# A change to a kernel

A Trainium2 kernel in raw Bass for eight cores. Each change is traced through the code before it is run; then its result is given, and at the end why.

## The inputs

From the reference program:

~~~python
D_MODEL = 1024
BATCH = 16
SEQ = 4096
DEPTH = 2
MOBA_HEADS = 8
MOBA_HEAD_DIM = D_MODEL // 16
MOBA_WIDTH = MOBA_HEADS * MOBA_HEAD_DIM
MOBA_BLOCK = 256
MOBA_TOP_BLOCKS = 3
MOBA_QUERY_BLOCK = 128
ROPE_THETA = 500000.0
ROPE_DIM = MOBA_HEAD_DIM // 4
GLA_HEADS = 4
GLA_KEY_DIM = D_MODEL // 8
GLA_VAL_DIM = D_MODEL // 8
GLA_K_WIDTH = GLA_HEADS * GLA_KEY_DIM
GLA_V_WIDTH = GLA_HEADS * GLA_VAL_DIM
GLA_GATE_RANK = 16
GLA_GATE_TAU = 16.0
GLA_CHUNK = 64
N_BRANCHES = 2
IN_SPLITS = (MOBA_WIDTH, MOBA_WIDTH, MOBA_WIDTH, GLA_K_WIDTH, GLA_K_WIDTH, GLA_V_WIDTH, GLA_V_WIDTH, GLA_GATE_RANK, D_MODEL, D_MODEL)
IN_COLS = 3 * MOBA_WIDTH + 2 * GLA_K_WIDTH + 2 * GLA_V_WIDTH + GLA_GATE_RANK + N_BRANCHES * D_MODEL
FFN_DIM = 7 * D_MODEL // 2
N_EXPERTS = 8
TOP_K = 2
EXPERT_DIM = 7 * D_MODEL // 2
MOE_TOKEN_BLOCK = 1024
N_DENSE_LAYERS = (DEPTH + 1) // 2
N_MOE_LAYERS = DEPTH // 2
DEEPNORM_ALPHA = (2 * DEPTH) ** 0.25
DEEPNORM_BETA = (8 * DEPTH) ** -0.25
def setup_inputs(seed: int = 0) -> dict:
    key = jax.random.key(seed)
    ks = jax.random.split(key, 20)
    def nrm(k, shape, scale):
        return jax.random.normal(k, shape, jnp.float32) * scale
    return {
        "x": nrm(ks[0], (BATCH, SEQ, D_MODEL), 1.0),
        "w_in": nrm(ks[1], (DEPTH, D_MODEL, IN_COLS), D_MODEL ** -0.5),
        "w_gla_gate_up": nrm(ks[2], (DEPTH, GLA_GATE_RANK, GLA_K_WIDTH), GLA_GATE_RANK ** -0.5),
        "b_gla_gate": nrm(ks[3], (DEPTH, GLA_K_WIDTH), 0.1),
        "gla_norm_g": 1.0 + nrm(ks[4], (DEPTH, GLA_V_WIDTH), 0.02),
        "w_branch_a": nrm(ks[5], (DEPTH, MOBA_WIDTH, D_MODEL), MOBA_WIDTH ** -0.5 * DEEPNORM_BETA),
        "w_branch_b": nrm(ks[6], (DEPTH, GLA_V_WIDTH, D_MODEL), GLA_V_WIDTH ** -0.5 * DEEPNORM_BETA),
        "w_out": nrm(ks[7], (DEPTH, D_MODEL, D_MODEL), D_MODEL ** -0.5 * DEEPNORM_BETA),
        "ln_mix_g": 1.0 + nrm(ks[8], (DEPTH, D_MODEL), 0.02),
        "ln_mix_b": nrm(ks[9], (DEPTH, D_MODEL), 0.02),
        "ffn_w_gate": nrm(ks[10], (N_DENSE_LAYERS, D_MODEL, FFN_DIM), D_MODEL ** -0.5),
        "ffn_w_up": nrm(ks[11], (N_DENSE_LAYERS, D_MODEL, FFN_DIM), D_MODEL ** -0.5),
        "ffn_w_down": nrm(ks[12], (N_DENSE_LAYERS, FFN_DIM, D_MODEL), FFN_DIM ** -0.5 * DEEPNORM_BETA),
        "moe_w_router": nrm(ks[13], (N_MOE_LAYERS, D_MODEL, N_EXPERTS), D_MODEL ** -0.5),
        "moe_w_gate": nrm(ks[14], (N_MOE_LAYERS, N_EXPERTS, D_MODEL, EXPERT_DIM), D_MODEL ** -0.5),
        "moe_w_up": nrm(ks[15], (N_MOE_LAYERS, N_EXPERTS, D_MODEL, EXPERT_DIM), D_MODEL ** -0.5),
        "moe_w_down": nrm(ks[16], (N_MOE_LAYERS, N_EXPERTS, EXPERT_DIM, D_MODEL), EXPERT_DIM ** -0.5 * DEEPNORM_BETA),
        "ln_ffn_g": 1.0 + nrm(ks[17], (DEPTH, D_MODEL), 0.02),
        "ln_ffn_b": nrm(ks[18], (DEPTH, D_MODEL), 0.02),
    }
~~~

## The kernel

This version passes the check below. Parts that the changes do not touch are left out, as marked.

~~~python
import math
from contextlib import ExitStack
import numpy as np
import concourse.bass as bass
import concourse.mybir as mybir
from concourse.bass_utils import run_bass_kernel_spmd
F32 = mybir.dt.float32
BF16 = mybir.dt.bfloat16
I32 = mybir.dt.int32
AF = mybir.ActivationFunctionType
ALU = mybir.AluOpType
AX = mybir.AxisListType
D = 1024
DEPTH = 2
# ... lines 15 to 17 left out
FF = 3584
NE = 8
IN_COLS = 5648
ALPHA = (2 * DEPTH) ** 0.25
LN_EPS = 1e-5
G = 512
NEG = -240000.0
BIG = 1.0e30
# ... lines 26 to 46 left out
        self.eng = eng
# ... lines 48 to 53 left out
        self.stream = None
        self.dval = 0
class Sched:
# ... lines 57 to 59 left out
        self.ops = {e: [] for e in ENGS}
# ... lines 61 to 64 left out
    def res(self, name):
        r = Res(name)
        self.all_res.append(r)
        return r
    def _newsem(self, name):
        self.nsem += 1
        return self.stack.enter_context(self.nc.semaphore(f"{name[:40]}_{self.nsem}"))
# ... lines 72 to 99 left out
    def op(self, eng, fn, reads=(), writes=()):
# ... lines 101 to 105 left out
        st = Stream(name)
        st.sem = self._newsem(name[:48])
        return st
    def dma(self, q, out, in_, reads=(), writes=(), sres=None, load=True, stream=None, fn=None):
        o = Op(q, fn if fn is not None else (lambda e: e.dma_start(out=out, in_=in_)))
        o.is_dma = True
        st = stream if stream is not None else (sres.stream_w if load else sres.stream_r)
        if stream is None and (st is None or st.count >= DMA_EPOCH or st.q != q):
            fl = self.free_streams[q]
            while fl and fl[-1].count >= DMA_EPOCH - 64:
                fl.pop()
            if fl:
                st = fl.pop()
            else:
                st = Stream(sres.name + ("_w" if load else "_r"))
                st.sem = self._newsem(st.name[:48])
                st.q = q
            self.live_streams.append(st)
            if load:
                sres.stream_w = st
            else:
                sres.stream_r = st
        st.count += 1
        o.stream = st
        o.dval = st.count * 16
        self._collect(o, reads, writes)
        self.ops[q].append(o)
        return o
# ... lines 134 to 142 left out
        for st in self.live_streams:
            self.free_streams[st.q].append(st)
        self.live_streams = []
    def emit(self, final_tokens=()):
        nc = self.nc
        esems = {}
        for e in ENGS:
            cnt = 0
            ep = 0
            for o in self.ops[e]:
# ... lines 153 to 160 left out
                if (e, ep) not in esems:
                    esems[(e, ep)] = self._newsem(f"s_{e}_{ep}")
        stats = {e: [0, 0] for e in ENGS}
        def run(e):
            def body(eng):
                known = {}
                for o in self.ops[e]:
                    need = {}
                    for t in o.deps:
                        if t.is_dma:
                            sem, val = t.stream.sem, t.dval
                        else:
                            sem, val = esems[(t.eng, t.epoch)], t.val
# ... lines 174 to 176 left out
                    for k, (sem, val) in need.items():
# ... lines 178 to 180 left out
                        eng.wait_ge(sem, val)
# ... lines 182 to 184 left out
                    if o.is_dma:
                        ins.then_inc(o.stream.sem, 16)
                    elif o.needs_inc:
                        ins.then_inc(esems[(e, o.epoch)], 1)
                if e == "pool":
                    for t in final_tokens:
                        eng.wait_ge(t.stream.sem, t.dval)
# ... lines 192 to 202 left out
def block_table():
    tab = {}
# ... lines 205 to 207 left out
        tab[key] = n
        n += 1
    for l in range(DEPTH):
        for name, _ in INP:
# ... lines 212 to 232 left out
    def __init__(self, S=4096, NSEQ=2, layers=(0, 1), do_mix=True, do_ffn=True, dbg=False, parts="AB", skip=()):
        self.S = S
        self.NSEQ = NSEQ
        self.T = S * NSEQ
# ... lines 237 to 243 left out
def build_program(cfg):
    S_, NSEQ, T = cfg.S, cfg.NSEQ, cfg.T
# ... lines 246 to 249 left out
    def din(name, shape, dt=F32):
        return nc.dram_tensor(name, list(shape), dt, kind="ExternalInput").ap()
# ... lines 252 to 263 left out
    f_d = din("ffn_w_down", [1, FF, D])
# ... lines 265 to 280 left out
    m_rT = din("moe_w_router_T", [NE, D])
    NTT = T // 128
    NGRP = (2 * T + NE * 511) // 512
# ... lines 284 to 289 left out
    tab, NBLKS = block_table()
    BASE_M = tab[("m", 0, "g", 0)]
    wsc_d = nc.dram_tensor("wsc", [BASE_M, 128, 4096], BF16, kind="Internal").ap()
    wsm = nc.dram_tensor("wsm", [NE * 21, 128, 4096], BF16, kind="Internal").ap()
# ... lines 294 to 296 left out
    wsc = _W()
    x1s = nc.dram_tensor("x1s", [T, D], F32, kind="Internal").ap()
    xs1 = nc.dram_tensor("xs1", [T, D], F32, kind="Internal").ap()
    yas = nc.dram_tensor("yas", [T // G, 128, 4, G], BF16, kind="Internal").ap()
    s2t = nc.dram_tensor("s2t", [NSLOT, 1], I32, kind="Internal").ap()
    ygs = nc.dram_tensor("ygs", [NSLOT, D], F32, kind="Internal").ap()
    y_out = nc.dram_tensor("y", [T, D], F32, kind="ExternalOutput").ap()
    dbg_t = {}
    if cfg.dbg:
        NGT = T // G
# ... lines 307 to 309 left out
    with ExitStack() as top:
        S = Sched(nc, top)
        r_wsc = [S.res(f"wsc{i}") for i in range(NBLKS)]
        r_x1s = [S.res(f"x1s{i}") for i in range(T // G)]
        r_xs1 = [S.res(f"xs1{i}") for i in range(T // G)]
        r_yas = [S.res(f"yas{i}") for i in range(T // G)]
        final_tokens = []
        r_dbg = S.res("dbg")
        pre = {"st": None, "ops": []}
        def pre_begin(name):
            pre["st"] = S.new_stream(name)
            pre["ops"] = []
        def pre_end():
            for o in pre["ops"]:
                o.dval = pre["st"].count * 16
        def conv(key, src, view):
            b = tab[key]
            if view == "c8":
                dst = wsc[b].rearrange("p (c n) -> p c n", c=8)
                s = src.rearrange("(c p) n -> p c n", p=128)
# ... lines 330 to 335 stand in the diff
            pre["ops"].append(S.dma("pool", dst, s, writes=[r_wsc[b]], sres=r_wsc[b], load=True, stream=pre["st"]))
        def prepass_layer(l):
            pre_begin(f"pre_l{l}a")
            for name, off in INP[:3]:
                conv((l, name), w_in[l][:, off:off + 512], "c8")
            pre_end()
            pre_begin(f"pre_l{l}")
            for name, off in INP[3:]:
                conv((l, name), w_in[l][:, off:off + 512], "c8")
            conv((l, "lg"), w_in[l][:, LG_OFF:LG_OFF + 16], "lg")
            conv((l, "wa"), w_ba[l], "c4")
            conv((l, "wb"), w_bb[l], "c4")
            conv((l, "wo0"), w_o[l][:, 0:512], "c8")
            conv((l, "wo1"), w_o[l][:, 512:1024], "c8")
            pre_end()
        def prepass_ffn():
            pre_begin("pre_ffn")
# ... lines 353 to 359 stand in the diff
                pre_begin(f"pre_moe{e}")
                for i in range(7):
                    conv(("m", e, "g", i), m_g[0][e][:, i * 512:(i + 1) * 512], "c8")
                    conv(("m", e, "u", i), m_u[0][e][:, i * 512:(i + 1) * 512], "c8")
                    conv(("m", e, "d", i), m_d[0][e][i * 512:(i + 1) * 512, :], "c4")
                pre_end()
        sbn = {"n": 0}
        def sb(st, name, shape, dt):
            sbn["n"] += 1
            return st.enter_context(nc.sbuf_tensor(f"{name}_{sbn['n']}", list(shape), dt))
        psb = [top.enter_context(nc.psum_tensor(f"ps{i}", [128, 512], F32)) for i in range(8)]
        r_ps = [S.res(f"ps{i}") for i in range(8)]
        identb = sb(top, "identb", [128, 128], BF16)
        r_ident = S.res("ident")
        S.dma("pool", identb[:], c_ident, writes=[r_ident], sres=r_ident)
        lgR = sb(top, "lgR", [128, T // 128, NE], F32)
        r_lgR = S.res("lgR")
        identf = sb(top, "identf", [128, 128], F32)
        r_identf = S.res("identf")
        S.dma("pool", identf[:], c_ident, writes=[r_identf], sres=r_identf)
        wring = []
        r_wring = []
        wstate = {"i": 0}
        def set_ring(st, n):
            wring[:] = [sb(st, f"wring{i}", [128, 4096], BF16) for i in range(n)]
            r_wring[:] = [S.res(f"wring{i}") for i in range(n)]
            wstate["i"] = 0
        def wload(key, view):
            i = wstate["i"] % len(wring)
            wstate["i"] += 1
            b = tab[key]
            if view == "lg":
                S.dma("sp", wring[i][:, 0:128], wsc[b][:, 0:128], reads=[r_wsc[b]], writes=[r_wring[i]], sres=r_wring[i])
            else:
                S.dma("sp", wring[i][:], wsc[b], reads=[r_wsc[b]], writes=[r_wring[i]], sres=r_wring[i])
            t = wring[i]
            if view == "c8":
                v = t[:].rearrange("p (c n) -> p c n", c=8)
            elif view == "c4":
                v = t[:].rearrange("p (c n) -> p c n", c=4)
            else:
                v = t[:, 0:128].rearrange("p (c n) -> p c n", c=8)
            return v, r_wring[i]
        def MM(out, lhsT, rhs, start, stop, R, W, **kw):
            S.op("pe", lambda e: e.matmul(out, lhsT=lhsT, rhs=rhs, start=start, stop=stop, **kw), reads=R, writes=W)
        def TR(out, in_, ident, R, W):
            S.op("pe", lambda e: e.transpose(out=out, in_=in_, identity=ident), reads=R, writes=W)
        def ACT(out, in_, func, R, W, **kw):
            S.op("act", lambda e: e.activation(out=out, in_=in_, func=func, **kw), reads=R, writes=W)
        def V(eng, meth, R, W, **kw):
            S.op(eng, lambda e: getattr(e, meth)(**kw), reads=R, writes=W)
        def layer_norm_tile(st_tiles, tin, r_tin, gb, bb, r_gbl, out, r_out, eng="dve"):
            stt, r_st = st_tiles
            V("dve", "bn_stats", [r_tin], [r_st], out=stt[:, 0:6], in_=tin[:, 0:512])
            V("dve", "bn_stats", [r_tin], [r_st], out=stt[:, 6:12], in_=tin[:, 512:1024])
            V("dve", "bn_aggr", [r_st], [r_st], out=stt[:, 12:14], in_=stt[:, 0:12])
            V("dve", "tensor_scalar_add", [r_st], [r_st], out=stt[:, 13:14], in0=stt[:, 13:14], scalar1=LN_EPS)
            ACT(stt[:, 13:14], stt[:, 13:14], AF.Sqrt, [r_st], [r_st])
            V("dve", "reciprocal", [r_st], [r_st], out=stt[:, 13:14], in_=stt[:, 13:14])
            V("dve", "tensor_scalar", [r_tin, r_st], [r_tin], out=tin[:], in0=tin[:], scalar1=stt[:, 12:13],
# ... lines 420 to 425 stand in the diff
            pst = [3, 4]
            PACCS, PTR, PMISC = (2, 5), 6, 7
            def cload(st, name, shape, dt, src, q="pool"):
                t = sb(st, name, shape, dt)
                r = S.res(name)
                S.dma(q, t[:], src, writes=[r], sres=r)
                return t, r
            with ExitStack() as st:
              if "A" in cfg.parts:
                  set_ring(st, 4)
                  cc, r_cc = cload(st, "cc", [128, NTS, 16], F32, c_cc.rearrange("(t p) k -> p t k", p=128))
                  ss, r_ss = cload(st, "ss", [128, NTS, 16], F32, c_ss.rearrange("(t p) k -> p t k", p=128))
                  cmb, r_cmb = cload(st, "cmb", [128, 4, 512], BF16, c_cmb.rearrange("c p n -> p c n"))
                  oh, r_oh = cload(st, "oh", [16, S_], BF16, c_oh)
                  onesb = sb(st, "onesb", [128, 1], BF16)
                  r_ones = S.res("onesb")
                  V("pool", "memset", [], [r_ones], ap=onesb[:], constant=1.0)
                  zerob = sb(st, "zerob", [128, 512], BF16)
# ... lines 444 to 452 left out
                  NXB = 2
                  xf = [sb(st, f"xf{i}", [128, D], F32) for i in range(NXB)]
                  r_xf = [S.res(f"xf{i}") for i in range(NXB)]
                  xb = [sb(st, f"xb{i}", [128, D], BF16) for i in range(NXB)]
                  r_xb = [S.res(f"xb{i}") for i in range(NXB)]
                  xT = sb(st, "xT", [128, 8, G], BF16)
                  r_xT = S.res("xT")
# ... lines 460 to 489 left out
                  ring = {"big": 0, "st": 0, "pt": 0, "x": 0}
                  def nbig():
                      i = pbig[ring["big"] % len(pbig)]
                      ring["big"] += 1
                      return i
                  def prelude(s, g):
                      QTb, r_QTb, BTb, r_BTb = QTs[g % 2], r_QTs[g % 2], BTs[g % 2], r_BTs[g % 2]
                      tok0 = s * S_ + g * G
                      gi = tok0 // G
                      for t in range(4):
                          i = ring["x"] % NXB
                          ring["x"] += 1
                          r0 = tok0 + t * 128
                          S.dma("sp", xf[i][:], x_src[r0:r0 + 128, :], reads=[r_xsrc[gi]], writes=[r_xf[i]], sres=r_xf[i])
                          ACT(xb[i][:], xf[i][:], AF.Copy, [r_xf[i]], [r_xb[i]])
                          ptr = psb[PTR][:].bitcast(BF16).rearrange("p (c n) -> p c n", c=8)
# ... lines 506 to 573 left out
                      for t in range(4 if "gate" not in cfg.skip else 0):
# ... lines 575 to 577 left out
                          pg = psb[PMISC][:, 128:256]
# ... lines 579 to 610 left out
                  def attend(s, g, pre):
                      QTb, r_QTb, BTb, r_BTb = QTs[g % 2], r_QTs[g % 2], BTs[g % 2], r_BTs[g % 2]
                      tok0 = s * S_ + g * G
                      gi = tok0 // G
# ... lines 615 to 638 left out
                      def emit_pv(h, c):
                          gk = c // 4
                          a_i = h % 2
                          PACC = PACCS[a_i]
                          acc = psb[PACC][:, 0:260].rearrange("p (q d) -> p q d", q=4)
# ... lines 644 to 686 left out
            with ExitStack() as st:
              if "B" in cfg.parts:
# ... lines 689 to 706 left out
                  NXB = 2
                  xf = [sb(st, f"xf_B{i}", [128, D], F32) for i in range(NXB)]
                  r_xf = [S.res(f"xf{i}") for i in range(NXB)]
                  xb = [sb(st, f"xb_B{i}", [128, D], BF16) for i in range(NXB)]
                  r_xb = [S.res(f"xb{i}") for i in range(NXB)]
                  xT = sb(st, "xT_B", [128, 8, G], BF16)
                  r_xT = S.res("xT")
# ... lines 714 to 743 left out
                  sg = sb(st, "sg_B", [128, 2, G], F32)
# ... lines 745 to 747 left out
                  tin = [sb(st, f"tin_B{i}", [128, D], F32) for i in range(2)]
                  r_tin = [S.res(f"tin{i}") for i in range(2)]
                  x1o = [sb(st, f"x1o_B{i}", [128, D], F32) for i in range(2)]
                  r_x1o = [S.res(f"x1o{i}") for i in range(2)]
                  lst = sb(st, "lst_B", [128, 16], F32)
                  r_lst = S.res("lst")
# ... lines 754 to 758 left out
                  ring = {"big": 0, "x": 0, "ln": 0}
                  pbigB = [0, 1, 2, 4, 5]
                  def nbig():
                      i = pbigB[ring["big"] % len(pbigB)]
                      ring["big"] += 1
                      return i
                  for s in range(NSEQ):
                      V("pool", "memset", [], [r_stf[0]], ap=stf[:], constant=0.0)
                      V("pool", "memset", [], [r_stb[0]], ap=stb[:], constant=0.0)
                      for g in range(NG):
                          tok0 = s * S_ + g * G
                          gi = tok0 // G
                          for t in range(4):
                              i = ring["x"] % NXB
                              ring["x"] += 1
                              r0 = tok0 + t * 128
                              S.dma("pool", xf[i][:], x_src[r0:r0 + 128, :], reads=[r_xsrc[gi]], writes=[r_xf[i]], sres=r_xf[i])
                              ACT(xb[i][:], xf[i][:], AF.Copy, [r_xf[i]], [r_xb[i]])
                              ptr = psb[PTR][:].bitcast(BF16).rearrange("p (c n) -> p c n", c=8)
# ... lines 778 to 860 left out
                          for t in range(4):
# ... lines 862 to 871 left out
                              for h in range(GH):
                                  V("dve", "tensor_scalar", [r_ps[PO], r_hn], [r_ob], out=ob[:, h * 128:(h + 1) * 128],
                                    in0=po[:, h * 128:(h + 1) * 128], scalar1=hn[:, 24 + 2 * h:25 + 2 * h], scalar2=hn[:, 32 + h:33 + h],
                                    op0=ALU.subtract, op1=ALU.mult)
                              V("dve", "tensor_tensor", [r_ob, r_gnt], [r_ob], out=ob[:], in0=ob[:], in1=gnt[:], op=ALU.mult)
                              V("dve", "tensor_tensor", [r_ob, r_rgs[t]], [r_yb], out=yb[:], in0=ob[:], in1=rgs[:, t, :], op=ALU.mult)
                              for kc in range(4):
                                  TR(ptr4[:, kc, :], yb[:, kc * 128:(kc + 1) * 128], identb[:], [r_yb, r_ident], [r_ps[PTR]])
                              V("dve", "tensor_copy", [r_ps[PTR]], [r_ybT], out=ybT[:, :, t * 128:(t + 1) * 128], in_=ptr4[:, 0:4, :])
                          wa_v, rwa = wload((l, "wa"), "c4")
                          wb_v, rwb = wload((l, "wb"), "c4")
                          for half in range(2):
                              ga_v, rga = wload((l, f"ga{half}"), "c8")
                              gb_v, rgb = wload((l, f"gb{half}"), "c8")
                              for mm_ in range(4):
                                  m = half * 4 + mm_
                                  cs = slice(mm_ * 128, (mm_ + 1) * 128)
                                  ms = slice(m * 128, (m + 1) * 128)
                                  pi = nbig()
                                  for c in range(8):
                                      MM(psb[pi][:], ga_v[:, c, cs], xT[:, c, :], c == 0, c == 7, [r_xT, rga], [r_ps[pi]])
                                  ACT(sg[:, 0, :], psb[pi][:], AF.Sigmoid, [r_ps[pi]], [r_sg[0]])
                                  pi = nbig()
                                  for c in range(4):
                                      MM(psb[pi][:], wa_v[:, c, ms], yaT[:, c, :], c == 0, c == 3, [r_yaT, rwa], [r_ps[pi]])
                                  V("dve", "tensor_tensor", [r_ps[pi], r_sg[0]], [r_sg[0]], out=sg[:, 0, :], in0=psb[pi][:], in1=sg[:, 0, :], op=ALU.mult)
                                  pi = nbig()
                                  for c in range(8):
                                      MM(psb[pi][:], gb_v[:, c, cs], xT[:, c, :], c == 0, c == 7, [r_xT, rgb], [r_ps[pi]])
                                  ACT(sg[:, 1, :], psb[pi][:], AF.Sigmoid, [r_ps[pi]], [r_sg[1]])
                                  pi = nbig()
                                  for c in range(4):
                                      MM(psb[pi][:], wb_v[:, c, ms], ybT[:, c, :], c == 0, c == 3, [r_ybT, rwb], [r_ps[pi]])
                                  V("dve", "tensor_tensor", [r_ps[pi], r_sg[1]], [r_sg[1]], out=sg[:, 1, :], in0=psb[pi][:], in1=sg[:, 1, :], op=ALU.mult)
                                  V("dve", "tensor_tensor", [r_sg[0], r_sg[1]], [r_mT], out=mT[:, m, :], in0=sg[:, 0, :], in1=sg[:, 1, :], op=ALU.add)
                          if cfg.dbg:
                              final_tokens.append(S.dma("pool", dbg_t["ybT"][gi], ybT[:], reads=[r_ybT], writes=[r_dbg], sres=r_dbg))
                              final_tokens.append(S.dma("pool", dbg_t["mT"][gi], mT[:], reads=[r_mT], writes=[r_dbg], sres=r_dbg))
                          wo_v0, rwo0 = wload((l, "wo0"), "c8")
                          wo_v1, rwo1 = wload((l, "wo1"), "c8")
                          for t in range(4):
                              i = ring["ln"] % 2
                              ring["ln"] += 1
                              r0 = tok0 + t * 128
                              S.dma("pool", tin[i][:], x_src[r0:r0 + 128, :], reads=[r_xsrc[gi]], writes=[r_tin[i]], sres=r_tin[i])
                              for half, (wv_, rw_) in enumerate(((wo_v0, rwo0), (wo_v1, rwo1))):
                                  pi = nbig()
                                  for c in range(8):
                                      MM(psb[pi][:], mT[:, c, t * 128:(t + 1) * 128], wv_[:, c, :], c == 0, c == 7, [r_mT, rw_], [r_ps[pi]])
                                  hs = slice(half * 512, (half + 1) * 512)
                                  V("dve", "scalar_tensor_tensor", [r_ps[pi], r_tin[i]], [r_tin[i]], out=tin[i][:, hs], in0=tin[i][:, hs],
                                    scalar=ALPHA, in1=psb[pi][:], op0=ALU.mult, op1=ALU.add)
                              layer_norm_tile((lst, r_lst), tin[i], r_tin[i], lnm_g, lnm_b, [r_lng, r_lnb], x1o[i][:], r_x1o[i], eng="dve")
                              if router:
                                  for e in range(NE):
                                      V("dve", "scalar_tensor_tensor", [r_x1o[i], r_wrB], [r_tin[i], r_lgR], out=tin[i][:], in0=x1o[i][:], scalar=1.0,
                                        in1=wrB[:, e, :], op0=ALU.mult, op1=ALU.mult, accum_out=lgR[:, r0 // 128, e:e + 1])
# ... lines 929 to 1076 stand in the diff
            NT = T // 128
            wsc_rows = wsm.rearrange("b p n -> (b p) n")
            moe_blk0 = [r_wsc[tab[("m", e, "g", 0)]] for e in range(NE)]
            r_s2t = S.res("s2t")
            r_s2t_parts = []
            r_yg = [S.res(f"yg{j}") for j in range(NGRP)]
            PTR, PMISC = 6, 7
            with ExitStack() as so:
                set_ring(so, 6)
                lg = sb(so, "mlg", [128, NT, 32], F32)
                r_lg = S.res("mlg")
                selm = sb(so, "selm", [128, NT, NE], F32)
                hot1 = sb(so, "hot1", [128, NT, NE], F32)
                hot2 = sb(so, "hot2", [128, NT, NE], F32)
                rankg = sb(so, "rankg", [128, NT, NE], F32)
                r_rt = S.res("route")
                cwk = sb(so, "cwk", [128, NT, 2], F32)
                r_cwk = S.res("cwk")
                run = sb(so, "runc", [128, 48], F32)
# ... lines 1096 to 1104 left out
                with ExitStack() as st:
                    if not cfg.do_mix:
                        wr = sb(st, "wr", [128, NE, D], F32)
                        r_wr = S.res("wr")
                        for e in range(NE):
                            S.dma("pool", wr[:, e, :], m_rT[e].partition_broadcast(128), writes=[r_wr], sres=r_wr)
                        xf = [sb(st, f"rxf{i}", [128, D], F32) for i in range(2)]
                        r_xf = [S.res(f"rxf{i}") for i in range(2)]
                        junk = sb(st, "rjunk", [128, D], F32)
                        r_junk = S.res("rjunk")
# ... lines 1115 to 1124 left out
                    cmp3 = sb(st, "cmp3", [128, NE, 16], F32)
                    ej = sb(st, "ej", [128, NGRP], F32)
                    widxf = sb(st, "widxf", [128, NGRP, 21], F32)
                    slotf = sb(st, "slotf", [128, NT, NE], F32)
                    stmp = sb(st, "rstmp", [128, NT, NE], F32)
# ... lines 1130 to 1136 left out
                    for i in range(NT):
                        b = i % 2
                        r0 = i * 128
# ... lines 1140 to 1146 left out
                        L = lg[:, i, 0:8]
                        m1 = lg[:, i, 8:9]
                        m2 = lg[:, i, 9:10]
                        L2 = lg[:, i, 18:26]
# ... lines 1151 to 1205 left out
                with ExitStack() as st:
# ... lines 1207 to 1210 left out
                    xT = sb(st, "exT", [128, 8, G], BF16)
                    r_xT = S.res("exT")
                    hT = sb(st, "ehT", [128, 28, G], BF16)
                    r_hT = [S.res(f"ehT{i}") for i in range(7)]
                    sgt = [sb(st, f"esgt{i}", [128, G], BF16) for i in range(2)]
                    r_sgt = [S.res(f"esgt{i}") for i in range(2)]
                    yo = [sb(st, f"eyo{i}", [128, D], F32) for i in range(4)]
                    r_yo = [S.res(f"eyo{i}") for i in range(4)]
                    ring = {"big": 0, "sg": 0}
                    pbig = [0, 1, 2, 3]
                    def nbig():
                        i = pbig[ring["big"] % len(pbig)]
                        ring["big"] += 1
                        return i
# ... lines 1225 to 1243 left out
                    for j in range(NGRP):
# ... lines 1245 to 1247 left out
                        for q in range(4):
                            PB = PTR if q % 2 == 0 else PMISC
                            ptr = psb[PB][:].bitcast(BF16).rearrange("p (c n) -> p c n", c=8)
# ... lines 1251 to 1253 left out
                        for bi in range(7):
                            wg_v, rwg = wload_dyn(j, bi, "c8")
                            wu_v, rwu = wload_dyn(j, 7 + bi, "c8")
                            for jn in range(4):
                                fc = bi * 4 + jn
                                js = slice(jn * 128, (jn + 1) * 128)
                                pg = nbig()
# ... lines 1261 to 1265 left out
                                pu = nbig()
# ... lines 1267 to 1269 left out
                        for half in range(2):
                            accp = [nbig() for _ in range(4)]
                            for bi in range(7):
                                wd_v, rwd = wload_dyn(j, 14 + bi, "c4")
                                for t in range(4):
                                    for jn in range(4):
                                        fc = bi * 4 + jn
                                        MM(psb[accp[t]][:], hT[:, fc, t * 128:(t + 1) * 128], wd_v[:, jn, half * 512:(half + 1) * 512],
                                           fc == 0, fc == 27, [r_hT[bi], rwd], [r_ps[accp[t]]])
                            hs = slice(half * 512, (half + 1) * 512)
# ... lines 1280 to 1285 left out
                with ExitStack() as st:
                    lnf_g = sb(st, "elnf_g", [128, D], F32)
                    lnf_b = sb(st, "elnf_b", [128, D], F32)
                    r_lnf = S.res("elnf")
# ... lines 1290 to 1295 left out
                    tin = [sb(st, f"otin{i}", [128, D], F32) for i in range(2)]
# ... lines 1297 to 1391 left out
    tab, _ = block_table()
# ... lines 1393 to 1398 left out
def kernel(**inputs):
    ncores = 8
    S_ = 4096
# ... lines 1402 to 1416 left out
    res = run_bass_kernel_spmd(nc, in_maps, core_ids=list(range(ncores)))
    out = np.concatenate([np.asarray(r["y"]).reshape(nseq, S_, D) for r in res.results], axis=0)
    return out.astype(np.float32)
~~~

## The check

Each version is built for the chip and then run in the instruction-level simulator with its race detector on. The run must end, and the outputs must be finite and agree with the reference within bounds. A version can fail by a data race, a semaphore race, a deadlock, NaN or inf, wrong values, a read of memory that it has not written, or a refusal by the build. The simulator fills memory that was never written with NaN and refuses most reads of bytes that still belong to an earlier tile.

## Change 1, to the kernel above

~~~diff
--- before.py
+++ after.py
@@ -330,6 +330,12 @@
             elif view == "c4":
                 dst = wsc[b].rearrange("p (c n) -> p c n", c=4)
                 s = src.rearrange("(c p) n -> p c n", p=128)
+            elif view == "d":
+                for half in range(2):
+                    dst = wsc[b][:, half * 2048:(half + 1) * 2048].rearrange("p (c n) -> p c n", c=4)
+                    s = src[:, half * 512:(half + 1) * 512].rearrange("(c p) n -> p c n", p=128)
+                    pre["ops"].append(S.dma("pool", dst, s, writes=[r_wsc[b]] if half else [], sres=r_wsc[b], load=True, stream=pre["st"]))
+                return
             elif view == "lg":
                 dst = wsc[b][:, 0:128].rearrange("p (c n) -> p c n", c=8)
                 s = src.rearrange("(c p) n -> p c n", p=128)
@@ -353,7 +359,7 @@
             for i in range(7):
                 conv(("f", "g", i), f_g[0][:, i * 512:(i + 1) * 512], "c8")
                 conv(("f", "u", i), f_u[0][:, i * 512:(i + 1) * 512], "c8")
-                conv(("f", "d", i), f_d[0][i * 512:(i + 1) * 512, :], "c4")
+                conv(("f", "d", i), f_d[0][i * 512:(i + 1) * 512, :], "d")
             pre_end()
         def prepass_moe(experts=range(NE)):
             for e in experts:
@@ -420,6 +426,21 @@
               scalar2=stt[:, 13:14], op0=ALU.subtract, op1=ALU.mult)
             V(eng, "tensor_tensor", [r_tin] + r_gbl, [r_tin], out=tin[:], in0=tin[:], in1=gb[:], op=ALU.mult)
             V(eng, "tensor_tensor", [r_tin] + r_gbl, [r_out], out=out, in0=tin[:], in1=bb[:], op=ALU.add)
+        def ln_stats(x, r_x, stt, r_st, k):
+            V("dve", "bn_stats", [r_x], [r_st], out=stt[:, k, 0:6], in_=x[:, 0:512])
+            V("dve", "bn_stats", [r_x], [r_st], out=stt[:, k, 6:12], in_=x[:, 512:1024])
+            V("dve", "bn_aggr", [r_st], [r_st], out=stt[:, k, 12:14], in_=stt[:, k, 0:12])
+        def ln_rstd(stt, r_st, ks, eps):
+            V("dve", "tensor_scalar_add", [r_st], [r_st], out=stt[:, ks, 14], in0=stt[:, ks, 13], scalar1=eps)
+            ACT(stt[:, ks, 14], stt[:, ks, 14], AF.Sqrt, [r_st], [r_st])
+        def ln_coef(stt, r_st, ks):
+            V("dve", "reciprocal", [r_st], [r_st], out=stt[:, ks, 14], in_=stt[:, ks, 14])
+            V("dve", "scalar_tensor_tensor", [r_st], [r_st], out=stt[:, ks, 15], in0=stt[:, ks, 12], scalar=-1.0, in1=stt[:, ks, 14],
+              op0=ALU.mult, op1=ALU.mult)
+        def ln_apply(x, r_x, stt, r_st, k, gb, bb, r_gb, out, r_out):
+            ACT(x[:], x[:], AF.Identity, [r_x, r_st], [r_x], scale=stt[:, k, 14:15], bias=stt[:, k, 15:16])
+            V("pool", "tensor_tensor", [r_x] + r_gb, [r_x], out=x[:], in0=x[:], in1=gb[:], op=ALU.mult)
+            V("pool", "tensor_tensor", [r_x] + r_gb, [r_out], out=out, in0=x[:], in1=bb[:], op=ALU.add)
         def phase_mixer(l, x_src, r_xsrc, hooks=(), router=False):
             hooks = list(hooks)
             pbig = [0, 1]
@@ -929,148 +950,114 @@
                               S.dma("pool", x1s[r0:r0 + 128, :], x1o[i][:], reads=[r_x1o[i]], writes=[r_x1s[gi]], sres=r_x1o[i], load=False)
             S.barrier()
         def phase_ffn(l, dst, r_dst, is_final):
-            moe = (l % 2 == 1)
+            NGRPS = T // G
             with ExitStack() as st:
-                set_ring(st, 6)
+                set_ring(st, 8)
                 lnf_g = sb(st, "lnf_g", [128, D], F32)
                 lnf_b = sb(st, "lnf_b", [128, D], F32)
                 r_lnf = S.res("lnf")
                 S.dma("pool", lnf_g[:], ln_fg[l].partition_broadcast(128), writes=[r_lnf], sres=r_lnf)
                 S.dma("pool", lnf_b[:], ln_fb[l].partition_broadcast(128), writes=[r_lnf], sres=r_lnf)
-                xf = [sb(st, f"fxf{i}", [128, D], F32) for i in range(2)]
-                r_xf = [S.res(f"fxf{i}") for i in range(2)]
+                xf = [[sb(st, f"fxf{i}_{t}", [128, D], F32) for t in range(4)] for i in range(2)]
+                r_xf = [[S.res(f"fxf{i}_{t}") for t in range(4)] for i in range(2)]
                 xb = [sb(st, f"fxb{i}", [128, D], BF16) for i in range(2)]
                 r_xb = [S.res(f"fxb{i}") for i in range(2)]
-                xT = sb(st, "fxT", [128, 8, G], BF16)
-                r_xT = S.res("fxT")
+                xT = [sb(st, f"fxT{i}", [128, 8, G], BF16) for i in range(2)]
+                r_xT = [[S.res(f"fxT{i}_{t}") for t in range(4)] for i in range(2)]
                 hT = sb(st, "hT", [128, 28, G], BF16)
                 r_hT = [S.res(f"hT{i}") for i in range(7)]
-                sgt = [sb(st, f"sgt{i}", [128, G], BF16) for i in range(2)]
-                r_sgt = [S.res(f"sgt{i}") for i in range(2)]
-                tin = [sb(st, f"ftin{i}", [128, D], F32) for i in range(4)]
-                r_tin = [S.res(f"ftin{i}") for i in range(4)]
-                yo = [sb(st, f"fyo{i}", [128, D], F32) for i in range(4)]
-                r_yo = [S.res(f"fyo{i}") for i in range(4)]
-                lst = sb(st, "flst", [128, 16], F32)
+                sgt = [sb(st, f"sgt{i}", [128, G], BF16) for i in range(3)]
+                r_sgt = [S.res(f"sgt{i}") for i in range(3)]
+                yo = [sb(st, f"fyo{i}", [128, D], F32) for i in range(2)]
+                r_yo = [S.res(f"fyo{i}") for i in range(2)]
+                lst = sb(st, "flst", [128, 4, 16], F32)
                 r_lst = S.res("flst")
-                if moe:
-                    wr = sb(st, "wr", [128, NE, D], F32)
-                    r_wr = S.res("wr")
-                    for e in range(NE):
-                        S.dma("pool", wr[:, e, :], m_rT[e].partition_broadcast(128), writes=[r_wr], sres=r_wr)
-                    acc = sb(st, "macc", [128, 4, D], F32)
-                    r_acc = [S.res(f"macc{t}") for t in range(4)]
-                    lg = sb(st, "mlg", [128, 4, 32], F32)
-                    r_lg = [S.res(f"mlg{t}") for t in range(4)]
-                    junk = sb(st, "mjunk", [128, D], F32)
-                    r_junk = S.res("mjunk")
-                ring = {"big": 0, "x": 0, "sg": 0, "ln": 0}
-                pbig = [0, 1, 2, 3]
-                pdn = [4, 5]
-                PTR = 6
+                ring = {"big": 0, "sg": 0, "yo": 0}
+                PTR = 7
                 def nbig():
-                    i = pbig[ring["big"] % len(pbig)]
+                    i = ring["big"] % 7
                     ring["big"] += 1
                     return i
-                for gi in range(T // G):
-                    tok0 = gi * G
+                def load_x(gi):
                     for t in range(4):
-                        i = ring["x"] % 2
-                        ring["x"] += 1
-                        r0 = tok0 + t * 128
-                        S.dma("pool", xf[i][:], x1s[r0:r0 + 128, :], reads=[r_x1s[gi]], writes=[r_xf[i]], sres=r_xf[i])
-                        ACT(xb[i][:], xf[i][:], AF.Copy, [r_xf[i]], [r_xb[i]])
-                        ptr = psb[PTR][:].bitcast(BF16).rearrange("p (c n) -> p c n", c=8)
-                        for c in range(8):
-                            TR(ptr[:, c, :], xb[i][:, c * 128:(c + 1) * 128], identb[:], [r_xb[i], r_ident], [r_ps[PTR]])
-                        V("dve", "tensor_copy", [r_ps[PTR]], [r_xT], out=xT[:, :, t * 128:(t + 1) * 128], in_=ptr)
-                        if moe:
-                            for e in range(NE):
-                                V("dve", "tensor_tensor", [r_xf[i], r_wr], [r_junk], out=junk[:], in0=xf[i][:],
-                                  in1=wr[:, e, :], op=ALU.mult)
-                                V("dve", "tensor_reduce", [r_junk], [r_lg[t]], out=lg[:, t, e:e + 1], in_=junk[:], axis=AX.X, op=ALU.add)
-                            L = lg[:, t, 0:8]
-                            m1 = lg[:, t, 8:9]
-                            m2 = lg[:, t, 9:10]
-                            E1 = lg[:, t, 10:18]
-                            L2 = lg[:, t, 18:26]
-                            V("dve", "tensor_reduce", [r_lg[t]], [r_lg[t]], out=m1, in_=L, axis=AX.X, op=ALU.max)
-                            V("dve", "tensor_scalar", [r_lg[t]], [r_lg[t]], out=E1, in0=L, scalar1=m1, scalar2=None, op0=ALU.is_ge)
-                            V("dve", "scalar_tensor_tensor", [r_lg[t]], [r_lg[t]], out=L2, in0=E1, scalar=-BIG, in1=L, op0=ALU.mult, op1=ALU.add)
-                            V("dve", "tensor_reduce", [r_lg[t]], [r_lg[t]], out=m2, in_=L2, axis=AX.X, op=ALU.max)
-                            V("dve", "tensor_scalar", [r_lg[t]], [r_lg[t]], out=E1, in0=L, scalar1=m2, scalar2=None, op0=ALU.is_ge)
-                            V("dve", "tensor_scalar", [r_lg[t]], [r_lg[t]], out=L2, in0=L, scalar1=m1, scalar2=None, op0=ALU.subtract)
-                            ACT(L2, L2, AF.Exp, [r_lg[t]], [r_lg[t]])
-                            V("dve", "tensor_tensor", [r_lg[t]], [r_lg[t]], out=L2, in0=L2, in1=E1, op=ALU.mult)
-                            V("dve", "tensor_reduce", [r_lg[t]], [r_lg[t]], out=lg[:, t, 26:27], in_=L2, axis=AX.X, op=ALU.add)
-                            V("dve", "reciprocal", [r_lg[t]], [r_lg[t]], out=lg[:, t, 26:27], in_=lg[:, t, 26:27])
-                            V("dve", "tensor_scalar", [r_lg[t]], [r_lg[t]], out=E1, in0=L2, scalar1=lg[:, t, 26:27], scalar2=None, op0=ALU.mult)
-                    for e in range(NE if moe else 1):
-                        kg = (lambda i: ("m", e, "g", i)) if moe else (lambda i: ("f", "g", i))
-                        ku = (lambda i: ("m", e, "u", i)) if moe else (lambda i: ("f", "u", i))
-                        kd = (lambda i: ("m", e, "d", i)) if moe else (lambda i: ("f", "d", i))
+                        r0 = gi * G + t * 128
+                        S.dma("sp", xf[gi % 2][t][:], x1s[r0:r0 + 128, :], reads=[r_x1s[gi]], writes=[r_xf[gi % 2][t]], sres=r_xf[gi % 2][t])
+                def cast_x(gi, t):
+                    V("pool", "tensor_copy", [r_xf[gi % 2][t]], [r_xb[t % 2]], out=xb[t % 2][:], in_=xf[gi % 2][t][:])
+                def trans_x(gi, t):
+                    ptr = psb[PTR][:].bitcast(BF16).rearrange("p (c n) -> p c n", c=8)
+                    for c in range(8):
+                        TR(ptr[:, c, :], xb[t % 2][:, c * 128:(c + 1) * 128], identb[:], [r_xb[t % 2], r_ident], [r_ps[PTR]])
+                    V("dve", "tensor_copy", [r_ps[PTR]], [r_xT[gi % 2][t]], out=xT[gi % 2][:, :, t * 128:(t + 1) * 128], in_=ptr)
+                def wload_half(bi, half):
+                    i = wstate["i"] % len(wring)
+                    wstate["i"] += 1
+                    b = tab[("f", "d", bi)]
+                    S.dma("sp", wring[i][:, 0:2048], wsc[b][:, half * 2048:(half + 1) * 2048], reads=[r_wsc[b]], writes=[r_wring[i]], sres=r_wring[i])
+                    return wring[i][:, 0:2048].rearrange("p (c n) -> p c n", c=4), r_wring[i]
+                def norm(gi):
+                    x, rx = xf[gi % 2], r_xf[gi % 2]
+                    ln_rstd(lst, r_lst, slice(0, 4), LN_EPS)
+                    ln_coef(lst, r_lst, slice(0, 4))
+                    for t in range(4):
+                        i = ring["yo"] % 2
+                        ring["yo"] += 1
+                        r0 = gi * G + t * 128
+                        ln_apply(x[t], rx[t], lst, r_lst, t, lnf_g, lnf_b, [r_lnf], yo[i][:], r_yo[i])
+                        o = S.dma("sp", dst[r0:r0 + 128, :], yo[i][:], reads=[r_yo[i]], writes=[r_dst[gi]], sres=r_yo[i], load=False)
+                        if is_final:
+                            final_tokens.append(o)
+                load_x(0)
+                for t in range(4):
+                    cast_x(0, t)
+                    trans_x(0, t)
+                for gi in range(NGRPS):
+                    xTb, r_xTb = xT[gi % 2], r_xT[gi % 2]
+                    for bi in range(7):
+                        wg_v, rwg = wload(("f", "g", bi), "c8")
+                        wu_v, rwu = wload(("f", "u", bi), "c8")
+                        for j in range(4):
+                            fc = bi * 4 + j
+                            js = slice(j * 128, (j + 1) * 128)
+                            pg = nbig()
+                            for c in range(8):
+                                MM(psb[pg][:], wg_v[:, c, js], xTb[:, c, :], c == 0, c == 7, r_xTb + [rwg], [r_ps[pg]])
+                            k = ring["sg"] % 3
+                            ring["sg"] += 1
+                            ACT(sgt[k][:], psb[pg][:], AF.Silu, [r_ps[pg]], [r_sgt[k]])
+                            pu = nbig()
+                            for c in range(8):
+                                MM(psb[pu][:], wu_v[:, c, js], xTb[:, c, :], c == 0, c == 7, r_xTb + [rwu], [r_ps[pu]])
+                            V("dve", "tensor_tensor", [r_ps[pu], r_sgt[k]], [r_hT[bi]], out=hT[:, fc, :], in0=psb[pu][:], in1=sgt[k][:], op=ALU.mult)
+                        if bi == 1 and gi > 0:
+                            norm(gi - 1)
+                        if bi == 3 and gi + 1 < NGRPS:
+                            load_x(gi + 1)
+                        if bi == 6 and gi + 1 < NGRPS:
+                            cast_x(gi + 1, 0)
+                            cast_x(gi + 1, 1)
+                    for half in range(2):
+                        accp = [nbig() for _ in range(4)]
                         for bi in range(7):
-                            wg_v, rwg = wload(kg(bi), "c8")
-                            wu_v, rwu = wload(ku(bi), "c8")
-                            for j in range(4):
-                                fc = bi * 4 + j
-                                js = slice(j * 128, (j + 1) * 128)
-                                pg = nbig()
-                                for c in range(8):
-                                    MM(psb[pg][:], wg_v[:, c, js], xT[:, c, :], c == 0, c == 7, [r_xT, rwg], [r_ps[pg]])
-                                k = ring["sg"] % 2
-                                ring["sg"] += 1
-                                ACT(sgt[k][:], psb[pg][:], AF.Silu, [r_ps[pg]], [r_sgt[k]])
-                                pu = nbig()
-                                for c in range(8):
-                                    MM(psb[pu][:], wu_v[:, c, js], xT[:, c, :], c == 0, c == 7, [r_xT, rwu], [r_ps[pu]])
-                                V("dve", "tensor_tensor", [r_ps[pu], r_sgt[k]], [r_hT[bi]], out=hT[:, fc, :], in0=psb[pu][:], in1=sgt[k][:], op=ALU.mult)
-                        dblocks = []
-                        for half in range(2):
-                            accp = [nbig() for _ in range(4)]
-                            for bi in range(7):
-                                wd_v, rwd = wload(kd(bi), "c4")
-                                for t in range(4):
-                                    for j in range(4):
-                                        fc = bi * 4 + j
-                                        MM(psb[accp[t]][:], hT[:, fc, t * 128:(t + 1) * 128], wd_v[:, j, half * 512:(half + 1) * 512],
-                                           fc == 0, fc == 27, [r_hT[bi], rwd], [r_ps[accp[t]]])
-                            hs = slice(half * 512, (half + 1) * 512)
+                            wd_v, rwd = wload_half(bi, half)
                             for t in range(4):
-                                if moe:
-                                    cw = lg[:, t, 10 + e:11 + e]
-                                    if e == 0:
-                                        V("dve", "tensor_scalar", [r_ps[accp[t]], r_lg[t]], [r_acc[t]], out=acc[:, t, hs], in0=psb[accp[t]][:],
-                                          scalar1=cw, scalar2=None, op0=ALU.mult)
-                                    else:
-                                        V("dve", "scalar_tensor_tensor", [r_ps[accp[t]], r_lg[t], r_acc[t]], [r_acc[t]], out=acc[:, t, hs],
-                                          in0=psb[accp[t]][:], scalar=cw, in1=acc[:, t, hs], op0=ALU.mult, op1=ALU.add)
-                                else:
-                                    if half == 0:
-                                        i = t
-                                        r0 = tok0 + t * 128
-                                        S.dma("pool", tin[i][:], x1s[r0:r0 + 128, :], reads=[r_x1s[gi]], writes=[r_tin[i]], sres=r_tin[i])
-                                        dblocks.append(i)
-                                    i = dblocks[t]
-                                    V("dve", "scalar_tensor_tensor", [r_ps[accp[t]], r_tin[i]], [r_tin[i]], out=tin[i][:, hs], in0=tin[i][:, hs],
-                                      scalar=ALPHA, in1=psb[accp[t]][:], op0=ALU.mult, op1=ALU.add)
-                                    if half == 1:
-                                        r0 = tok0 + t * 128
-                                        layer_norm_tile((lst, r_lst), tin[i], r_tin[i], lnf_g, lnf_b, [r_lnf], yo[i][:], r_yo[i], eng="pool")
-                                        o = S.dma("pool", dst[r0:r0 + 128, :], yo[i][:], reads=[r_yo[i]], writes=[r_dst[gi]], sres=r_yo[i], load=False)
-                                        if is_final:
-                                            final_tokens.append(o)
-                    if moe:
+                                for j in range(4):
+                                    fc = bi * 4 + j
+                                    MM(psb[accp[t]][:], hT[:, fc, t * 128:(t + 1) * 128], wd_v[:, j, :],
+                                       fc == 0, fc == 27, [r_hT[bi], rwd], [r_ps[accp[t]]])
+                            if gi + 1 < NGRPS and bi in (2, 5):
+                                t = half * 2 + bi // 3
+                                trans_x(gi + 1, t)
+                                if t < 2:
+                                    cast_x(gi + 1, t + 2)
+                        hs = slice(half * 512, (half + 1) * 512)
+                        x, rx = xf[gi % 2], r_xf[gi % 2]
                         for t in range(4):
-                            i = t
-                            r0 = tok0 + t * 128
-                            S.dma("pool", tin[i][:], x1s[r0:r0 + 128, :], reads=[r_x1s[gi]], writes=[r_tin[i]], sres=r_tin[i])
-                            V("dve", "scalar_tensor_tensor", [r_acc[t], r_tin[i]], [r_tin[i]], out=tin[i][:], in0=tin[i][:],
-                              scalar=ALPHA, in1=acc[:, t, :], op0=ALU.mult, op1=ALU.add)
-                            layer_norm_tile((lst, r_lst), tin[i], r_tin[i], lnf_g, lnf_b, [r_lnf], yo[i][:], r_yo[i], eng="pool")
-                            o = S.dma("pool", dst[r0:r0 + 128, :], yo[i][:], reads=[r_yo[i]], writes=[r_dst[gi]], sres=r_yo[i], load=False)
-                            if is_final:
-                                final_tokens.append(o)
+                            V("dve", "scalar_tensor_tensor", [r_ps[accp[t]], rx[t]], [rx[t]], out=x[t][:, hs], in0=x[t][:, hs],
+                              scalar=ALPHA, in1=psb[accp[t]][:], op0=ALU.mult, op1=ALU.add)
+                            if half == 1:
+                                ln_stats(x[t], rx[t], lst, r_lst, t)
+                norm(NGRPS - 1)
             S.barrier()
         def phase_moe(l, dst, r_dst, is_final):
             IOA = bass.IndirectOffsetOnAxis
~~~

### Trace

1. The hunks, in order.
- `conv` gains view "d": two pool DMAs per block, into columns 0:2048 and 2048:4096 of `wsc[b]`. Only the second names `r_wsc[b]` as written.
- `prepass_ffn` uses "d" for the seven down blocks.
- New helpers `ln_stats`, `ln_rstd`, `ln_coef` and `ln_apply` work on a `[128, 4, 16]` statistics tile.
- `phase_ffn` loses its MoE branch and `tin`. It gets a ring of 8, `xf` 2x4, `xT` x2, `sgt` x3, `yo` x2, compute banks 0-6 and transpose bank 7. Its x loads and y stores move to "sp". `norm(gi-1)`, `load_x`, `cast_x` and `trans_x` are interleaved with the matmuls.

2. Layout of the "d" view. For half 1, `dst` is [128, 4, 512] over columns 2048:4096. `s` is source columns 512:1024 of 512 rows, seen as `(c p) n -> p c n`, also [128, 4, 512]. Element (p, c, n) is down row `bi*512 + c*128 + p`. `wload_half` brings back 2048 contiguous columns as [128, 4, 512], and the matmul uses `wd_v[:, j, :]` with `fc = bi*4 + j`. `hT[:, fc, ...]` has hidden row `fc*128 + p`, which matches. Output column is `half*512 + n`, stored to `x[t][:, hs]`. Layout agrees.

3. Can a reader of half 0 start before its bytes land, since that DMA has `writes=[]`? The reader depends on the half 1 DMA. `pre_end` sets `o.dval = pre["st"].count * 16` on every op in the list. `dma` increments `st.count` for both halves, so `pre_ffn` has 7*(1+1+2) = 28 DMAs and the value is 448. Each DMA adds 16 only in total, so 448 means that all 28 have landed. The wait is therefore for the whole stream, not for one DMA whose completion might overtake another. Nothing printed reads or writes these ffn blocks earlier. The missing resource hides no hazard.

4. Space per partition: ring 8*8 = 64 KiB, gains and biases 8, `xf` 32, `xb` 4, `xT` 16, `hT` 28, `sgt` 3, `yo` 8, `lst` 256 bytes. That makes about 163 KiB, plus top tiles `lgR` 2 KiB, `identb` and `identf` under 1 KiB. The Trainium skill's SBUF page gives about 208 KiB usable, so there is over 40 KiB of room.

5. PSUM. The first gate takes bank 0, its up bank 1, then 2, 3 and so on modulo 7. A group takes 56 + 8 = 64 banks. In group 0 half 0 gets 56..59, banks 0-3, and half 1 gets 60..63, banks 4, 5, 6, 0. Bank 0 in half 1 was half 0's first accumulator. Its evacuation names `r_ps[accp[t]]` as read, issued before half 1's matmuls, so the start matmul waits. Group 1 begins at 64, bank 1, also evacuated by a tracked read. Four successive values modulo 7 are always distinct. `trans_x` runs amid open accumulation groups but writes only bank 7, so it clears bits in no accumulator's bank.

6. Transposes. For group 1, during group 0: `cast_x(1,0)` and `cast_x(1,1)` at bi 6 fill `xb[0]` and `xb[1]`. Half 0 bi 2 gives t = 0, then `cast_x(1,2)` into `xb[0]`. Half 0 bi 5 gives t = 1, then `cast_x(1,3)` into `xb[1]`. Half 1 bi 2 and 5 give t = 2 and 3. All four quarters of `xT[1]` are written once before group 1's gates, which read `r_xTb`, all four resources. `xT[1]`'s earlier readers are matmuls of group -1 (none) or, for a middle group, of gi-1, recorded as reads. The last group skips all of this through `gi + 1 < NGRPS`.

7. Life of `xf`. Does `load_x(gi+1)` overwrite rows still needed? In group 5 it is issued at bi 3 into `xf[0]`, which holds group 4. `norm(4)` came at bi 1, and its ACT and pool operations name `rx[t]`, so the load waits on them. The cast of group 6 is recorded before group 6's ALPHA update, and that update writes `rx[t]`, hence waits for the cast's read. The residual is the float32 x1 itself, as formerly loaded in `tin`. For 16 groups, `norm(15)` runs after the loop on `xf[1]`. Every group is stored once.

8. Statistics. `ln_stats` writes columns 0:12 and 12:14 of row k, for t = 0..3 after half 1's final update of both halves. `ln_rstd` reads column 13 into 14, Sqrt, then the reciprocal, and column 15 = mean * -1 * rstd. `ln_apply` gives x*rstd - mean*rstd, then gain and bias. Every column is written before it is read. The next group's `ln_stats` follow `norm` in issue order and name `r_lst`, which `ln_apply` reads. The column slice is [128, 4] with a step of 16 elements, a plain element step in the row. Is the activation legal? The skill's ScalarE page gives `func(scale*in + bias)` with `[128,1]` pointer operands for both, which is the form used. Pool operands are all SBUF, and no Vector instruction has two PSUM inputs.

9. Can moving stores to "sp" deadlock? The store for group 0 sits in sp's stream after the bi 1 weight loads of group 1. It waits on pool, ACT and DVE work fed by group 0's down matmuls, whose `wload_half` DMAs are earlier on sp. Each recorded dependency points to an operation recorded before, so no cycle is possible. `pre_end` raises values only to DMAs of the same stream, all enqueued before any ffn reader. Pool work in `norm` may stand behind prepass DMAs, which is delay only.

10. Semaphores. `xf` tiles have one load stream each. The second load waits for readers that waited for the first, so increments of one count never mix. `yo[i]` is the same: pool's rewrite waits for the store of that slot. Ring slots partly filled by `[:, 0:2048]` are read only in those columns, and the slot resource covers the whole tile. `st.q != q` and `free_streams[q]` keep queues apart. Sp streams in this phase number 8 + 8 + 2 = 18. The total cannot be formed, since the hidden lines hold other streams and epochs.

11. Removed waits. `tin` loads and their waits disappear with the tiles. The MoE branch goes too, and `phase_moe` is a separate function. The call sites are left out, so whether layer 1 could reach `phase_ffn` is not shown.

12. No fault found. The riskiest new access is the half 0 scratch write without a resource, which `o.dval = pre["st"].count * 16` closes. What remains is the semaphore total and the hidden call sites. The forecast is a pass.

Verdict before the run: it passes the check (chance of passing: 88 in 100).

### Result

The version passed the check. It also gave the right result on a Trainium2 chip.

## Why change 1 passed

A near version deadlocked:

~~~text
DeadlockException: Deadlock detected!
simulate(): machine quiescent with 5 timeline(s) still parked — deadlock:
  Core 0: PL waits for an instruction of its own.
  Core 0: PL is stuck at I-166107 (EventSemaphore, just before kernel.py:110): pre_ffn_17 (Sem116) is 48 and must be >= 448. PL I-166108 (DMACopy, kernel.py:110) would add 16, but comes 1 instruction after this wait, on the same engine; 24 more instructions would add to it.
[cut]
~~~

From that version to this one:

~~~diff
--- before.py
+++ after.py
@@ -335,5 +335,5 @@
                     dst = wsc[b][:, half * 2048:(half + 1) * 2048].rearrange("p (c n) -> p c n", c=4)
                     s = src[:, half * 512:(half + 1) * 512].rearrange("(c p) n -> p c n", p=128)
-                    pre["ops"].append(S.dma("pool", dst, s, writes=[r_wsc[b]], sres=r_wsc[b], load=True, stream=pre["st"]))
+                    pre["ops"].append(S.dma("pool", dst, s, writes=[r_wsc[b]] if half else [], sres=r_wsc[b], load=True, stream=pre["st"]))
                 return
             elif view == "lg":
~~~

The change could most easily have broken inside the new "d" view, where two Pool DMAs of one prepass batch share the resource `r_wsc[b]`. `pre_end` sets `o.dval = pre["st"].count * 16` on every DMA of the batch. For `pre_ffn` that is 7 * (1 + 1 + 2) = 28 DMAs, so 448. A dependency on any of them becomes a wait for all 28.

In the near version both halves named `r_wsc[b]` as written, so half 1 depended on half 0. The message fits exactly: 48 is three DMAs (gate block 0, up block 0, down block 0 half 0). The next, I-166108, is half 1, and Pool's wait for 448 stands right in front of it. 3 + 1 + 24 = 28: the other 25 increments sit behind that wait on Pool itself.

Here `writes=[r_wsc[b]] if half else []` records no dependency between the halves, which write disjoint columns. The batch is issued without the wait. Readers stay safe, because they depend on half 1, and its raised value of 448 covers half 0 too. The rule comes from the code and the message: a DMA must not depend on another of its own batch once the value is raised to the batch total. The body of `_collect` is left out; the message shows that the wait was made.

The trace in hindsight. The forecast was right. Step 3 decided the data side: 28 DMAs, 448, and readers wait for the whole stream. It never asked what naming the resource twice would do, which is what the empty list prevents.

Step 9 is false in "Each recorded dependency points to an operation recorded before, so no cycle is possible": after `pre_end`, a dependency on an earlier DMA waits for 448, which includes DMAs issued later. Its next sentence considers only "any ffn reader", not a writer inside the batch. This version has no such writer dependency, so the conclusion stands for another reason.

The open doubts of steps 10 and 11, the semaphore total and the call sites, rested on left-out lines; the pass settles them for this configuration.

To carry over. When one DMA of a batch is split in two and the batch's completion values are later raised to the batch total, check that no DMA of the batch depends on another of it, and that readers still depend on one whose raised value covers both parts.
